# A change to a kernel

A Trainium2 kernel in raw Bass for eight cores. Each change is traced through the code before it is run; then its result is given, and at the end why.

## The inputs

From the reference program:

~~~python
D_MODEL = 1024
BATCH = 8
SEQ = 2048
DEPTH = 1
CHUNK = 64
D_PLE = 256
D_A = 512
H_A = 4
DK_A = D_A // H_A
DV_A = D_A // H_A
D_B = 512
H_B = 4
DK_B = (D_B // 2) // H_B
DV_B = D_B // H_B
GLA_RANK = 16
GLA_TAU = 16
NORM_EPS = 1e-6
IN_WIDTHS = (D_A, D_A, D_A, D_A,
             H_B * DK_B, H_B * DK_B, D_B, D_B,
             GLA_RANK,
             D_MODEL, D_MODEL)
D_IN = 4 * D_A + 2 * H_B * DK_B + 2 * D_B + GLA_RANK + 2 * D_MODEL
def setup_inputs(seed: int = 0) -> dict:
    key = jax.random.key(seed)
    ks = jax.random.split(key, 18)
    f32 = jnp.float32
    nrm = lambda k, shape, s: jax.random.normal(k, shape, f32) * s
    return {
        "x": nrm(ks[0], (BATCH, SEQ, D_MODEL), 1.0),
        "p": nrm(ks[1], (DEPTH, BATCH, SEQ, D_PLE), 1.0),
        "w_in": nrm(ks[2], (DEPTH, D_MODEL, D_IN), D_MODEL ** -0.5),
        "lb_logits": nrm(ks[3], (DEPTH + 1, D_A), 0.5),
        "w_gla_up": nrm(ks[4], (DEPTH, GLA_RANK, H_B * DK_B), GLA_RANK ** -0.5),
        "b_gla": nrm(ks[5], (DEPTH, H_B * DK_B), 0.1),
        "norm_pre": 1.0 + nrm(ks[6], (DEPTH, D_MODEL), 0.02),
        "norm_post": 1.0 + nrm(ks[7], (DEPTH, D_MODEL), 0.02),
        "head_norm_a": 1.0 + nrm(ks[8], (DEPTH, D_A), 0.02),
        "head_norm_b": 1.0 + nrm(ks[9], (DEPTH, D_B), 0.02),
        "w_branch_a": nrm(ks[10], (DEPTH, D_A, D_MODEL), D_A ** -0.5),
        "w_branch_b": nrm(ks[11], (DEPTH, D_B, D_MODEL), D_B ** -0.5),
        "w_out": nrm(ks[12], (DEPTH, D_MODEL, D_MODEL), D_MODEL ** -0.5),
        "w_ple": nrm(ks[13], (DEPTH, D_PLE, D_MODEL), D_PLE ** -0.5),
        "w_ple_gate": nrm(ks[14], (DEPTH, D_MODEL, D_MODEL), D_MODEL ** -0.5),
        "norm_ple": 1.0 + nrm(ks[15], (DEPTH, D_MODEL), 0.02),
    }
~~~

## The kernel

This version passes the check below. Parts that the changes do not touch are left out, as marked.

~~~python
import contextlib
import numpy as np
import concourse.bass as bass
import concourse.mybir as mybir
from concourse.alu_op_type import AluOpType as ALU
from concourse.bass_utils import run_bass_kernel_spmd
F32 = mybir.dt.float32
BF16 = mybir.dt.bfloat16
AF = mybir.ActivationFunctionType
T = 2048
D = 1024
NT = 16
NS = 4
DIN = 5648
EPS = 1e-6
class Arena:
    def __init__(self, nc, name, nbytes, ap=None):
        self.words = nbytes // 4
        if ap is None:
            self.t = nc.alloc_sbuf_tensor(name, [128, self.words], F32)
            self.ap = self.t.ap()
        else:
            self.ap = ap
        self.off = 0
        self.hi = 0
        self.last = (0, 0)
    def sub(self, rng):
        off, words = rng
        return Arena(None, None, words * 4, ap=self.ap[:, off:off + words])
    def mark(self):
        return self.off
    def reset(self, m):
        self.off = m
# ... lines 34 to 52 left out
def mm_acc(pe, out, pairs):
    n = len(pairs)
    for i, (l, r) in enumerate(pairs):
        ins = pe.matmul(out, lhsT=l, rhs=r, start=(i == 0), stop=(i == n - 1))
    return ins
def build_nc():
    nc = bass.Bass("TRN2", target_bir_lowering=False)
    def din(name, shape):
        return nc.dram_tensor(name, list(shape), F32, kind="ExternalInput").ap()
    x_d = din("x", [T, D])
    p_d = din("p", [T, 256])
    win_d = din("w_in", [D, DIN])
    wa_d = din("w_a", [512, D])
# ... lines 66 to 80 left out
    out_d = nc.dram_tensor("out", [T, D], F32, kind="ExternalOutput").ap()
# ... lines 82 to 87 left out
    with contextlib.ExitStack() as st:
        ar = Arena(nc, "arena", 206 * 1024)
        banks = [st.enter_context(nc.psum_tensor("bank%d" % i, [128, 512], F32)) for i in range(8)]
        def sem(name):
            return st.enter_context(nc.semaphore(name))
        def bankf(i):
            return banks[i][:]
        def bankb(i):
            return banks[i][:].bitcast(BF16)
# ... lines 97 to 131 left out
        st0 = [a0.alloc([4], F32) for _ in range(2)]
        tmp = [[ar.alloc([512], F32) for _ in range(6)] for _ in range(2)]
        qTs = [ar.alloc([4, 512], BF16) for _ in range(2)]
        kTs = [ar.alloc([4, 512], BF16) for _ in range(2)]
# ... lines 136 to 167 left out
        x1T = [ax.alloc([8, 128], BF16) for _ in range(2)]
        psb = [ax.alloc([256], F32) for _ in range(2)]
        pb = [ax.alloc([256], BF16) for _ in range(2)]
        pT = [ax.alloc([2, 128], BF16) for _ in range(2)]
        junkCs = [ao.alloc([512], BF16) for _ in range(4)]
# ... lines 173 to 183 left out
        d_xc = [sem("d_xc%d" % i) for i in range(2)]
        d_pc = [sem("d_pc%d" % i) for i in range(2)]
        d_out = [sem("d_out%d" % i) for i in range(2)]
        g_const, v_lbd, a_lbt, v_c, a_lnc, v_const = [
            sem(n) for n in ("g_const", "v_lbd", "a_lbt", "v_c", "a_lnc", "v_const")]
        a_xsq, a_xln, a_xrs, v_hb, p_htr, v_hT = [
            sem(n) for n in ("a_xsq", "a_xln", "a_xrs", "v_hb", "p_htr", "v_hT")]
        p_q, p_f, p_a16, p_z, a_aT, a_tq, a_tf, a_ln, a_E, a_N = [
            sem(n) for n in ("p_q", "p_f", "p_a16", "p_z", "a_aT", "a_tq", "a_tf", "a_ln", "a_E", "a_N")]
        v_sc, v_qg, v_ec, v_qT, v_kT, g_qz, g_kz = [
            sem(n) for n in ("v_sc", "v_qg", "v_ec", "v_qT", "v_kT", "g_qz", "g_kz")]
# ... lines 195 to 201 left out
        p_y, a_ysq, v_ys, v_ym, g_yr, v_yo, g_x1, a_x1b, p_xtr, a_x1T = [
            sem(n) for n in ("p_y", "a_ysq", "v_ys", "v_ym", "g_yr", "v_yo", "g_x1", "a_x1b", "p_xtr", "a_x1T")]
        g_pb, p_ptr, a_pT, p_e, a_esq, v_es, v_em, g_er, v_en, p_gt, a_gt, v_ge, v_out = [
            sem(n) for n in ("g_pb", "p_ptr", "a_pT", "p_e", "a_esq", "v_es", "v_em", "g_er", "v_en", "p_gt", "a_gt",
                             "v_ge", "v_out")]
        def blocks(S):
            return [4 * S + b for b in range(4)] if S < 4 else [16 + 2 * (S - 4) + b for b in range(2)]
        def block_of(j):
            return (j // 4, j % 4) if j < 16 else (4 + (j - 16) // 2, (j - 16) % 2)
        def ready(S):
            return blocks(S)[-1] + 1
        def prep_at(S, tt):
            if S + 1 < 4:
                return blocks(S + 1)[tt]
            if S + 1 < 8 and tt % 2 == 0:
                return blocks(S + 1)[tt // 2]
            return None
        def finished_at(S, tt):
            if S + 1 < 4:
                return blocks(S + 1)[tt - 1:tt + 1] if tt % 2 else []
            if S + 1 < 8:
                return [prep_at(S, tt)] if tt % 2 == 0 else []
            return []
        block = st.enter_context(nc.Block())
        @block.sync
        def _(sp):
            sp.dma_start(out=gpre_bc, in_=gpre_d.partition_broadcast(128).rearrange("p a b -> p (a b)")).then_inc(d_gpre, 16)
            sp.dma_start(out=xs[0], in_=x_d[0:128, :]).then_inc(d_x[0], 16)
            sp.dma_start(out=xs[1], in_=x_d[128:256, :]).then_inc(d_x[1], 16)
            sp.dma_start(out=xs[2], in_=x_d[256:384, :]).then_inc(d_x[2], 16)
            sp.dma_start(out=sm_lbl, in_=lbl_d).then_inc(d_lbl, 16)
            sp.dma_start(out=mask01, in_=mask01_d).then_inc(d_m01, 16)
            sp.dma_start(out=maskbd, in_=maskbd_d).then_inc(d_mbd, 16)
            sp.dma_start(out=hna, in_=hna_d).then_inc(d_hna, 16)
            sp.dma_start(out=hnb, in_=hnb_d).then_inc(d_hnb, 16)
            sp.dma_start(out=bgl, in_=bgl_d).then_inc(d_bgl, 16)
            for t in range(3, NT):
                sp.wait_ge(v_hb, t - 2)
                sp.dma_start(out=xs[t % 3], in_=x_d[t * 128:(t + 1) * 128, :]).then_inc(d_x[t % 3], 16)
            for k in range(8):
                if k >= 2:
                    if k % 2 == 0:
                        sp.wait_ge(g_wab, k // 2)
                    else:
                        sp.wait_ge(v_wab, k // 2)
                src = wa_v[:, k, :] if k < 4 else wb_v[:, k - 4, :]
                sp.dma_start(out=stage[k % 2], in_=src).then_inc(d_stg[k % 2], 16)
            sp.wait_ge(p_v, 32)
            sp.wait_ge(p_g, 32)
            sp.dma_start(out=gpost_bc, in_=gpost_d.partition_broadcast(128).rearrange("p a b -> p (a b)")).then_inc(d_gpost, 16)
            sp.wait_ge(v_on, 32)
            sp.wait_ge(g_on, 32)
            sp.wait_ge(g_Sb, 63)
            sp.wait_ge(a_oT, 32)
            sp.dma_start(out=gple_bc, in_=gple_d.partition_broadcast(128).rearrange("p a b -> p (a b)")).then_inc(d_gple, 16)
            sp.wait_ge(p_ob, 32)
            for t in range(NT):
                if t >= 2:
                    sp.wait_ge(v_out, 2 * (t - 1))
                    sp.dma_start(out=out_d[(t - 2) * 128:(t - 1) * 128, :], in_=yo[t % 2]).then_inc(d_out[t % 2], 16)
                    sp.wait_ge(g_pb, t - 1)
                sp.dma_start(out=xsC[t % 2], in_=x_d[t * 128:(t + 1) * 128, :]).then_inc(d_xc[t % 2], 16)
                sp.dma_start(out=psb[t % 2], in_=p_d[t * 128:(t + 1) * 128, :]).then_inc(d_pc[t % 2], 16)
            for t in range(NT - 2, NT):
                sp.wait_ge(v_out, 2 * (t + 1))
                sp.dma_start(out=out_d[t * 128:(t + 1) * 128, :], in_=yo[t % 2]).then_inc(d_out[t % 2], 16)
            sp.wait_ge(d_out[0], 16 * 8)
            sp.wait_ge(d_out[1], 16 * 8)
        @block.gpsimd
        def _(pool):
            pool.dma_start(out=ident, in_=ident_d).then_inc(d_ident, 16)
            pool.dma_start(out=wup[0:16, :], in_=wup_d).then_inc(d_wup, 16)
            pool.memset(epsc, EPS)
            pool.memset(onec, 1.0)
            pool.memset(nhalf, -0.5).then_inc(g_const, 1)
            for i in range(4):
                pool.dma_start(out=bufX[:, :, i * 512:(i + 1) * 512],
                               in_=win_v[:, :, i * 512:(i + 1) * 512]).then_inc(d_wA[i], 16)
            def pow_rstd(G):
                st4 = st4s[G % 2]
                pool.wait_ge(v_ms, G + 1)
                pool.tensor_tensor(out=st4[:, 8:12], in0=st4[:, 4:8], in1=nhalf[:, 0:4], op=ALU.pow).then_inc(g_pw, 1)
            def gate_o(G):
                pool.wait_ge(v_on, G + 1)
                pool.wait_ge(v_G, G + 1)
                if G >= 2:
                    pool.wait_ge(p_tro, G - 1)
                pool.tensor_tensor(out=onbs[G % 2], in0=on1.rearrange("p h c -> p (h c)"), in1=Gs[G % 2],
                                   op=ALU.mult).then_inc(g_on, 1)
            def state_out(S, tt, c):
                nblk = 4 if S < 4 else 2
                cg = 2 * (4 * S + tt) + c
                cl8 = 2 * tt + c
                pool.wait_ge(v_T, cg + 1)
                if cg >= 1:
                    pool.wait_ge(p_oi, cg)
                ebc = ecs[S % 3][:, 0:nblk, cl8:cl8 + 1].to_broadcast([128, nblk, 128])
                pool.tensor_tensor(out=Sbs[(cg + 1) % 2][:, 0:nblk, :], in0=Tts[cg % 2][:, 0:nblk, :], in1=ebc,
                                   op=ALU.mult).then_inc(g_Sb, 1)
            for S in range(8):
                for tt in range(4):
                    G = 4 * S + tt
                    if S == 1 and tt == 0:
                        pool.wait_ge(v_hT, NT)
                        for i, (c0_, w) in enumerate([(0, 512), (512, 512), (1024, 512), (1536, 16)]):
                            pool.dma_start(out=bufY[:, :, c0_:c0_ + w],
                                           in_=win_v[:, :, 2048 + c0_:2048 + c0_ + w]).then_inc(d_wB[i], 16)
                    if S == 3 and tt == 0:
                        pool.wait_ge(p_oi, 24)
                        pool.memset(qTs[0], 0.0).then_inc(g_qz, 1)
                    if S == 4 and tt == 0:
                        pool.wait_ge(p_oi, 32)
                        pool.memset(qTs[1], 0.0).then_inc(g_qz, 1)
                        pool.wait_ge(p_pst, 32)
                        for i in range(2):
                            pool.memset(kts[i], 0.0).then_inc(g_kz, 1)
                    if S == 5 and tt == 0:
                        for i in range(4):
                            pool.dma_start(out=bufX[:, :, i * 512:(i + 1) * 512],
# ... lines 321 to 328 left out
            gate_o(31)
            pool.wait_ge(v_const, 1)
            pool.wait_ge(p_v, 32)
            pool.wait_ge(p_g, 32)
            for k in range(0, 8, 2):
                pool.wait_ge(d_stg[0], 16 * (k // 2 + 1))
                sc = hna2[:, k:k + 1] if k < 4 else hnb2[:, k - 4:k - 3]
                pool.tensor_scalar(out=Wab[:, k, :], in0=stage[0], scalar1=sc, scalar2=0.0,
                                   op0=ALU.mult, op1=ALU.add).then_inc(g_wab, 1)
            def out_weights():
                for i in range(2):
                    pool.dma_start(out=Wout[:, :, i * 512:(i + 1) * 512],
                                   in_=wout_v[:, :, i * 512:(i + 1) * 512]).then_inc(d_wout[i], 16)
                pool.dma_start(out=Wple, in_=wple_v).then_inc(d_wple, 16)
            for u in range(32):
                s, fb = divmod(u, 8)
                if u == 0:
                    pool.wait_ge(p_tro, 32)
                    pool.wait_ge(p_pst, 64)
                    pool.wait_ge(v_on, 32)
                    pool.wait_ge(a_oT, 32)
                    out_weights()
                pool.wait_ge(v_ya, u + 1)
                pool.wait_ge(v_yb, u + 1)
                pool.tensor_tensor(out=ypT[:, fb, s * 512:(s + 1) * 512], in0=tas[u % 2], in1=tbs[u % 2],
                                   op=ALU.add).then_inc(g_yp, 1)
            pool.wait_ge(p_zb, 32)
            for i in range(2):
                pool.dma_start(out=Wg[:, :, i * 512:(i + 1) * 512],
                               in_=wg_v[:, :, i * 512:(i + 1) * 512]).then_inc(d_wg[i], 16)
            for t in range(NT):
                sl = t % 2
                sC = stC[sl]
                pool.wait_ge(d_pc[sl], 16 * (t // 2 + 1))
                if t >= 2:
                    pool.wait_ge(p_ptr, t - 1)
                pool.tensor_copy(out=pb[sl], in_=psb[sl]).then_inc(g_pb, 1)
                pool.wait_ge(v_ym, t + 1)
                pool.tensor_tensor(out=sC[:, 4:5], in0=sC[:, 3:4], in1=nhalf[:, 0:1], op=ALU.pow).then_inc(g_yr, 1)
                pool.wait_ge(v_em, t + 1)
                pool.tensor_tensor(out=sC[:, 12:13], in0=sC[:, 11:12], in1=nhalf[:, 0:1], op=ALU.pow).then_inc(g_er, 1)
                pool.wait_ge(v_yo, 2 * (t + 1))
                pool.wait_ge(d_xc[sl], 16 * (t // 2 + 1))
                pool.tensor_tensor(out=xsC[sl], in0=xsC[sl], in1=yo[sl], op=ALU.add).then_inc(g_x1, 1)
        @block.scalar
        def _(act):
            act.wait_ge(v_lbd, 1)
            act.activation(out=lbt, in_=lbd, func=AF.Tanh, scale=0.5).then_inc(a_lbt, 1)
            act.wait_ge(v_c, 1)
            act.activation(out=lnc1, in_=c1, func=AF.Ln).then_inc(a_lnc, 1)
            act.wait_ge(g_const, 1)
            for t in range(NT):
                s0 = st0[t % 2]
                act.wait_ge(d_x[t % 3], 16 * (t // 3 + 1))
                if t >= 1:
                    act.wait_ge(a_xsq, t)
                if t >= 2:
                    act.wait_ge(v_hb, t - 1)
                act.activation(out=junk0, in_=xs[t % 3], func=AF.Square, accum_out=s0[:, 0:1]).then_inc(a_xsq, 1)
                act.wait_ge(a_xsq, t + 1)
                act.activation(out=s0[:, 1:2], in_=s0[:, 0:1], func=AF.Ln, scale=1.0 / D,
                               bias=epsc[:, 0:1]).then_inc(a_xln, 1)
                act.wait_ge(a_xln, t + 1)
                act.activation(out=s0[:, 2:3], in_=s0[:, 1:2], func=AF.Exp, scale=-0.5).then_inc(a_xrs, 1)
            def gates_tanh(j):
                t1, t2 = tmp[j % 2][0:2]
                act.wait_ge(p_q, j + 1)
                if j >= 2:
                    act.wait_ge(v_qT, j - 1)
                    act.wait_ge(v_kT, j - 1)
                act.activation(out=t1, in_=bankf(0), func=AF.Tanh, scale=0.5).then_inc(a_tq, 1)
                act.wait_ge(p_f, j + 1)
                act.activation(out=t2, in_=bankf(1), func=AF.Tanh, scale=0.5).then_inc(a_tf, 1)
            def log_f(j):
                t2, t3 = tmp[j % 2][1:3]
                b = block_of(j)[1]
                act.wait_ge(a_tf, j + 1)
                if j >= 2:
                    act.wait_ge(v_sc, j - 1)
                act.wait_ge(v_c, 1)
                act.activation(out=t3, in_=t2, func=AF.Ln, scale=c1[:, b:b + 1], bias=c0[:, b:b + 1]).then_inc(a_ln, 1)
            def copy_aT(S):
                act.wait_ge(p_a16, S - 3)
                act.activation(out=aTs[S % 2][0:16, :], in_=bankf(4)[0:16, :], func=AF.Copy).then_inc(a_aT, 1)
            def gate_exp(j):
                t1 = tmp[j % 2][0]
                b = block_of(j)[1]
                act.wait_ge(p_z, j - 15)
                act.wait_ge(v_qT, j - 1)
                act.wait_ge(v_const, 1)
                act.activation(out=t1, in_=bankf(4), func=AF.Exp, scale=-1.0, bias=nbgl[:, b:b + 1]).then_inc(a_tf, 1)
            def log_alpha(j):
                t1, t3 = tmp[j % 2][0], tmp[j % 2][2]
                act.wait_ge(a_tf, j + 1)
                act.wait_ge(v_sc, j - 1)
                act.activation(out=t3, in_=t1, func=AF.Ln, bias=onec[:, 0:1]).then_inc(a_ln, 1)
            def decays(j):
                t4, Ebt, Enb = tmp[j % 2][3:6]
                b = block_of(j)[1]
                act.wait_ge(v_sc, j + 1)
                if j >= 2:
                    act.wait_ge(v_qT, j - 1)
                    act.wait_ge(v_kT, j - 1)
                if j < 16:
                    act.activation(out=Ebt, in_=t4, func=AF.Exp).then_inc(a_E, 1)
                    act.activation(out=Enb, in_=t4, func=AF.Exp, scale=-1.0, bias=lnc1[:, b:b + 1]).then_inc(a_N, 1)
                else:
                    act.activation(out=Ebt, in_=t4, func=AF.Exp, scale=-1.0 / 16).then_inc(a_E, 1)
                    act.activation(out=Enb, in_=t4, func=AF.Exp, scale=1.0 / 16).then_inc(a_N, 1)
            def copy_v(G):
                act.wait_ge(p_v, G + 1)
                if G >= 2:
                    act.wait_ge(p_pst, 2 * (G - 1))
                act.activation(out=vbfs[G % 2], in_=bankf(2), func=AF.Copy).then_inc(a_v, 1)
            def tanh_g(G):
                act.wait_ge(p_g, G + 1)
                if G >= 2:
                    act.wait_ge(v_G, G - 1)
                act.activation(out=tgs[G % 2], in_=bankf(2), func=AF.Tanh, scale=0.5).then_inc(a_tg, 1)
            def copy_kt(S, G):
                kt = kts[G % 2]
                nblk = 4 if S < 4 else 2
                tpk = bankb(3)[:, 0:nblk * 128].rearrange("p (b c) -> p b c", b=nblk)
                act.wait_ge(p_trk, G + 1)
                if G >= 2:
                    act.wait_ge(p_pst, 2 * (G - 1))
                if S < 4:
                    act.activation(out=kt, in_=tpk, func=AF.Copy).then_inc(a_kt, 1)
                else:
                    act.wait_ge(g_kz, 2)
                    ktv = kt.rearrange("p (b h) c -> p b h c", h=2)
                    act.activation(out=ktv[:, :, 0, 0:64], in_=tpk[:, :, 0:64], func=AF.Copy)
                    act.activation(out=ktv[:, :, 1, 64:128], in_=tpk[:, :, 64:128], func=AF.Copy).then_inc(a_kt, 1)
            def squares_o(G):
                op_ = bankf(5).rearrange("p (h c) -> p h c", h=4)
                st4 = st4s[G % 2]
                act.wait_ge(p_oi, 2 * G + 2)
                if G >= 1:
                    act.wait_ge(a_sq, G)
                if G >= 2:
                    act.wait_ge(v_ms, G - 1)
                for h in range(4):
                    ins = act.activation(out=junk4[:, h, :], in_=op_[:, h, :], func=AF.Square,
                                         accum_out=st4[:, h:h + 1])
                ins.then_inc(a_sq, 1)
            def copy_oT(G):
                oT = oTa if G < 16 else oTb
                tl = slice((G % 16) * 128, (G % 16 + 1) * 128)
                tpo = bankb(7)[:, 512:1024].rearrange("p (b c) -> p b c", b=4)
                act.wait_ge(p_tro, G + 1)
                act.activation(out=oT[:, :, tl], in_=tpo, func=AF.Copy).then_inc(a_oT, 1)
            act.wait_ge(a_lnc, 1)
            for j0 in (0, 2):
                gates_tanh(j0)
                gates_tanh(j0 + 1)
                log_f(j0)
                log_f(j0 + 1)
                decays(j0)
                decays(j0 + 1)
            for S in range(8):
                for tt in range(4):
                    G = 4 * S + tt
                    j = prep_at(S, tt)
                    if S >= 3 and S < 7 and tt == 0:
                        copy_aT(S + 1)
                    if G > 0:
                        squares_o(G - 1)
                    copy_v(G)
                    copy_kt(S, G)
                    if j is not None and j < 16:
                        gates_tanh(j)
                    if j is not None and j >= 16:
                        gate_exp(j)
                    tanh_g(G)
                    for i in finished_at(S, tt):
                        if i < 16:
                            log_f(i)
                        else:
                            log_alpha(i)
                    for i in finished_at(S, tt):
                        decays(i)
                    if G > 0:
                        copy_oT(G - 1)
            squares_o(31)
            copy_oT(31)
            act.wait_ge(g_on, 32)
            act.wait_ge(p_tro, 32)
            for u in range(32):
                b0 = 4 * (u % 2)
                act.wait_ge(p_za, u + 1)
                if u >= 2:
                    act.wait_ge(g_yp, u - 1)
                act.activation(out=tas[u % 2], in_=bankf(b0), func=AF.Sigmoid).then_inc(a_za, 1)
                act.wait_ge(p_zb, u + 1)
                act.activation(out=tbs[u % 2], in_=bankf(b0 + 1), func=AF.Sigmoid).then_inc(a_zb, 1)
            def cast_x1(t):
                act.wait_ge(g_x1, t + 1)
                if t >= 2:
                    act.wait_ge(p_xtr, t - 1)
                act.activation(out=x1b[t % 2], in_=xsC[t % 2], func=AF.Copy).then_inc(a_x1b, 1)
            def gate_rows(t):
                act.wait_ge(p_xtr, t + 1)
                if t >= 2:
                    act.wait_ge(p_gt, 2 * (t - 1))
                act.activation(out=x1T[t % 2], in_=bankb(7).rearrange("p (k c) -> p k c", k=8),
                               func=AF.Copy).then_inc(a_x1T, 1)
                for hf in range(2):
                    act.wait_ge(p_gt, 2 * t + hf + 1)
                    if t >= 2:
                        act.wait_ge(v_ge, 2 * (t - 2) + hf + 1)
                    act.activation(out=tgC[t % 2][:, hf * 512:(hf + 1) * 512], in_=bankf(hf),
                                   func=AF.Sigmoid).then_inc(a_gt, 1)
            for t in range(NT):
                sl = t % 2
                sC = stC[sl]
                if t > 0:
                    cast_x1(t - 1)
                for hf in range(2):
# ... lines 547 to 549 left out
                    if t >= 2:
                        act.wait_ge(v_ys, t - 1)
                    act.activation(out=junkCs[hf], in_=bankf(4 + hf), func=AF.Square,
                                   accum_out=sC[:, hf:hf + 1]).then_inc(a_ysq, 1)
                act.wait_ge(p_ptr, t + 1)
                if t >= 2:
                    act.wait_ge(p_e, 2 * (t - 1))
                act.activation(out=pT[sl], in_=bankb(6)[:, 0:256].rearrange("p (k c) -> p k c", k=2),
                               func=AF.Copy).then_inc(a_pT, 1)
                for hf in range(2):
                    act.wait_ge(p_e, 2 * t + hf + 1)
                    if t >= 1:
                        act.wait_ge(a_esq, 2 * t - 1 + hf)
                    if t >= 2:
                        act.wait_ge(v_es, t - 1)
                    act.activation(out=junkCs[2 + hf], in_=bankf(2 + hf), func=AF.Square,
                                   accum_out=sC[:, 8 + hf:9 + hf]).then_inc(a_esq, 1)
                if t > 0:
                    gate_rows(t - 1)
            cast_x1(NT - 1)
            gate_rows(NT - 1)
        @block.vector
        def _(dve):
            dve.wait_ge(d_lbl, 16)
            dve.tensor_tensor(out=lbd, in0=sm_lbl[:, 0:4], in1=sm_lbl[:, 4:8], op=ALU.subtract).then_inc(v_lbd, 1)
            dve.wait_ge(a_lbt, 1)
            dve.tensor_scalar(out=c0, in0=lbt, scalar1=0.25, scalar2=0.75, op0=ALU.mult, op1=ALU.add)
            dve.tensor_scalar(out=c1, in0=lbt, scalar1=-0.25, scalar2=0.25, op0=ALU.mult,
                              op1=ALU.add).then_inc(v_c, 1)
            dve.wait_ge(d_bgl, 16)
            dve.tensor_scalar(out=nbgl, in0=bgl, scalar1=-1.0, scalar2=None, op0=ALU.mult)
            dve.wait_ge(d_hna, 16)
            dve.tensor_scalar(out=hna2, in0=hna, scalar1=0.5, scalar2=None, op0=ALU.mult)
            dve.wait_ge(d_hnb, 16)
            dve.tensor_scalar(out=hnb2, in0=hnb, scalar1=0.5, scalar2=None, op0=ALU.mult).then_inc(v_const, 1)
            def copy_hT(t):
                dve.wait_ge(p_htr, t + 1)
                dve.tensor_copy(out=hT[:, :, t * 128:(t + 1) * 128],
                                in_=bankb(6 + t % 2).rearrange("p (k c) -> p k c", k=8)).then_inc(v_hT, 1)
            dve.wait_ge(d_gpre, 16)
            for t in range(NT):
                dve.wait_ge(a_xrs, t + 1)
                if t >= 2:
                    dve.wait_ge(p_htr, t - 1)
                dve.scalar_tensor_tensor(out=hb[t % 2], in0=xs[t % 3], scalar=st0[t % 2][:, 2:3], in1=gpre_bc,
                                         op0=ALU.mult, op1=ALU.mult).then_inc(v_hb, 1)
                if t >= 1:
                    copy_hT(t - 1)
            copy_hT(NT - 1)
            def silu_q(j):
                t1 = tmp[j % 2][0]
                dve.wait_ge(a_tq, j + 1)
                dve.scalar_tensor_tensor(out=t1, in0=t1, scalar=1.0, in1=bankf(0), op0=ALU.add,
                                         op1=ALU.mult).then_inc(v_qg, 1)
            def scan(j):
                t3, t4 = tmp[j % 2][2:4]
                dve.wait_ge(a_ln, j + 1)
                if j >= 2:
                    dve.wait_ge(a_N, j - 1)
                dve.tensor_tensor_scan(out=t4, data0=mask01, data1=t3, initial=0.0, op0=ALU.mult,
                                       op1=ALU.add).then_inc(v_sc, 1)
            def q_and_k(j):
                S, b = block_of(j)
                t1, t2, t3, t4, Ebt, Enb = tmp[j % 2]
                qT, kT = qTs[S % 2], kTs[S % 2]
                dve.wait_ge(a_E, j + 1)
# ... lines 616 to 622 left out
                if j < 16:
                    dve.wait_ge(v_qg, j + 1)
                    dve.scalar_tensor_tensor(out=qT[:, b, :], in0=t1, scalar=-0.5 * 128 ** -0.5, in1=Ebt,
                                             op0=ALU.mult, op1=ALU.mult).then_inc(v_qT, 1)
                    dve.wait_ge(a_N, j + 1)
                    dve.scalar_tensor_tensor(out=kT[:, b, :], in0=t2, scalar=-1.0, in1=Enb, op0=ALU.add,
                                             op1=ALU.mult).then_inc(v_kT, 1)
                else:
                    dve.wait_ge(p_q, j + 1)
                    dve.wait_ge(g_qz, min(S - 3, 2))
                    dve.scalar_tensor_tensor(out=qT[0:64, 2 * b, :], in0=bankf(0)[0:64, :], scalar=64 ** -0.5,
                                             in1=Ebt[0:64, :], op0=ALU.mult, op1=ALU.mult)
                    dve.scalar_tensor_tensor(out=qT[64:128, 2 * b + 1, :], in0=bankf(0)[64:128, :],
                                             scalar=64 ** -0.5, in1=Ebt[64:128, :], op0=ALU.mult,
                                             op1=ALU.mult).then_inc(v_qT, 1)
                    dve.wait_ge(p_f, j + 1)
                    dve.wait_ge(a_N, j + 1)
                    dve.tensor_tensor(out=kT[:, b, :], in0=bankf(1), in1=Enb, op=ALU.mult).then_inc(v_kT, 1)
            def mask_scores(G):
                scp = bankf(4).rearrange("p (h c) -> p h c", h=4)
                dve.wait_ge(p_sc, G + 1)
                if G >= 2:
                    dve.wait_ge(p_oi, 2 * (G - 1))
                dve.tensor_tensor(out=smks[G % 2], in0=scp, in1=maskbd.unsqueeze(1).to_broadcast([128, 4, 128]),
                                  op=ALU.mult).then_inc(v_smk, 1)
            def silu_g(G):
                dve.wait_ge(a_tg, G + 1)
                if G >= 2:
                    dve.wait_ge(g_on, G - 1)
                dve.scalar_tensor_tensor(out=Gs[G % 2], in0=tgs[G % 2], scalar=1.0, in1=bankf(2), op0=ALU.add,
                                         op1=ALU.mult).then_inc(v_G, 1)
            def state(S, tt, c):
                nblk = 4 if S < 4 else 2
# ... lines 656 to 670 left out
                for b in range(nblk):
                    ins = dve.scalar_tensor_tensor(out=Tts[cg % 2][:, b, :], in0=Tts[(cg + 1) % 2][:, b, :],
                                                   scalar=ecp[:, b, pcol:pcol + 1], in1=pp[:, b, :], op0=ALU.mult,
                                                   op1=ALU.add)
                ins.then_inc(v_T, 1)
            def mean_sq(G):
                st4 = st4s[G % 2]
                dve.wait_ge(a_sq, G + 1)
                if G >= 2:
                    dve.wait_ge(v_on, G - 1)
                dve.tensor_scalar(out=st4[:, 4:8], in0=st4[:, 0:4], scalar1=1.0 / 128, scalar2=EPS, op0=ALU.mult,
                                  op1=ALU.add).then_inc(v_ms, 1)
            def norm_o(G):
                st4 = st4s[G % 2]
                dve.wait_ge(g_pw, G + 1)
                if G >= 1:
                    dve.wait_ge(g_on, G)
                dve.tensor_tensor(out=on1, in0=bankf(5).rearrange("p (h c) -> p h c", h=4),
                                  in1=st4[:, 8:12].unsqueeze(2).to_broadcast([128, 4, 128]),
                                  op=ALU.mult).then_inc(v_on, 1)
            dve.wait_ge(d_m01, 16)
            dve.wait_ge(d_mbd, 16)
            for j0 in (0, 2):
                silu_q(j0)
                silu_q(j0 + 1)
                scan(j0)
                scan(j0 + 1)
                q_and_k(j0)
                q_and_k(j0 + 1)
            for S in range(8):
                for tt in range(4):
                    G = 4 * S + tt
# ... lines 703 to 706 left out
                    if G > 0:
                        norm_o(G - 1)
                    if j is not None and j < 16:
                        silu_q(j)
                    silu_g(G)
# ... lines 712 to 722 left out
            for k in range(1, 8, 2):
                dve.wait_ge(d_stg[1], 16 * (k // 2 + 1))
                sc = hna2[:, k:k + 1] if k < 4 else hnb2[:, k - 4:k - 3]
                dve.tensor_scalar(out=Wab[:, k, :], in0=stage[1], scalar1=sc, scalar2=None,
                                  op0=ALU.mult).then_inc(v_wab, 1)
            for u in range(32):
                b0 = 4 * (u % 2)
                dve.wait_ge(a_za, u + 1)
                dve.wait_ge(p_oa, u + 1)
                dve.tensor_tensor(out=tas[u % 2], in0=tas[u % 2], in1=bankf(b0 + 2), op=ALU.mult).then_inc(v_ya, 1)
                dve.wait_ge(a_zb, u + 1)
                dve.wait_ge(p_ob, u + 1)
                dve.tensor_tensor(out=tbs[u % 2], in0=tbs[u % 2], in1=bankf(b0 + 3), op=ALU.mult).then_inc(v_yb, 1)
            def gated_rows(t):
                sl = t % 2
                for hf in range(2):
                    hs = slice(hf * 512, (hf + 1) * 512)
                    dve.wait_ge(a_gt, 2 * t + hf + 1)
                    dve.wait_ge(v_en, 2 * t + hf + 1)
                    dve.tensor_tensor(out=en[sl][:, hs], in0=tgC[sl][:, hs], in1=en[sl][:, hs],
                                      op=ALU.mult).then_inc(v_ge, 1)
                    dve.wait_ge(v_ge, 2 * t + hf + 1)
                    dve.wait_ge(g_x1, t + 1)
                    dve.tensor_tensor(out=yo[sl][:, hs], in0=en[sl][:, hs], in1=xsC[sl][:, hs],
                                      op=ALU.add).then_inc(v_out, 1)
            dve.wait_ge(d_gpost, 16)
            dve.wait_ge(d_gple, 16)
            dve.wait_ge(p_ob, 32)
            for t in range(NT):
                sl = t % 2
                sC = stC[sl]
                dve.wait_ge(a_ysq, 2 * (t + 1))
                dve.tensor_tensor(out=sC[:, 2:3], in0=sC[:, 0:1], in1=sC[:, 1:2], op=ALU.add).then_inc(v_ys, 1)
                dve.wait_ge(v_ys, t + 1)
                dve.tensor_scalar(out=sC[:, 3:4], in0=sC[:, 2:3], scalar1=1.0 / D, scalar2=EPS, op0=ALU.mult,
                                  op1=ALU.add).then_inc(v_ym, 1)
                dve.wait_ge(a_esq, 2 * (t + 1))
                dve.tensor_tensor(out=sC[:, 10:11], in0=sC[:, 8:9], in1=sC[:, 9:10], op=ALU.add).then_inc(v_es, 1)
                dve.wait_ge(v_es, t + 1)
                dve.tensor_scalar(out=sC[:, 11:12], in0=sC[:, 10:11], scalar1=1.0 / D, scalar2=EPS, op0=ALU.mult,
                                  op1=ALU.add).then_inc(v_em, 1)
                for hf in range(2):
                    hs = slice(hf * 512, (hf + 1) * 512)
                    dve.wait_ge(g_yr, t + 1)
                    if t >= 2:
                        dve.wait_ge(d_out[sl], 16 * (t // 2))
                    dve.scalar_tensor_tensor(out=yo[sl][:, hs], in0=bankf(4 + hf), scalar=sC[:, 4:5],
                                             in1=gpost_bc[:, hs], op0=ALU.mult, op1=ALU.mult).then_inc(v_yo, 1)
                for hf in range(2):
                    hs = slice(hf * 512, (hf + 1) * 512)
                    dve.wait_ge(g_er, t + 1)
                    if t >= 2:
                        dve.wait_ge(v_out, 2 * (t - 2) + hf + 1)
                    dve.scalar_tensor_tensor(out=en[sl][:, hs], in0=bankf(2 + hf), scalar=sC[:, 12:13],
                                             in1=gple_bc[:, hs], op0=ALU.mult, op1=ALU.mult).then_inc(v_en, 1)
                if t > 0:
                    gated_rows(t - 1)
            gated_rows(NT - 1)
        @block.tensor
        def _(pe):
            pe.wait_ge(d_ident, 16)
            for t in range(NT):
                tpb = bankb(6 + t % 2).rearrange("p (k c) -> p k c", k=8)
                pe.wait_ge(v_hb, t + 1)
                if t >= 2:
                    pe.wait_ge(v_hT, t - 1)
                for k in range(8):
                    ins = pe.transpose(out=tpb[:, k, :], in_=hb[t % 2][:, k * 128:(k + 1) * 128], identity=ident)
                ins.then_inc(p_htr, 1)
            def cols(S):
                return (0, 512, 1024, 1536, bufX) if S < 4 else (0, 256, 512, 1024, bufY)
            def q_proj(j):
                S, b = block_of(j)
                c, W = cols(S)[0] + b * 128, cols(S)[4]
                tok = slice((S % 4) * 512, (S % 4 + 1) * 512)
                if j < 16:
                    pe.wait_ge(v_hT, 4 * (S + 1))
                    pe.wait_ge(d_wA[0], 16)
                    if j >= 1:
# ... lines 802 to 807 left out
            def f_proj(j):
# ... lines 809 to 815 left out
                else:
                    pe.wait_ge(d_wB[0], 16)
                    pe.wait_ge(a_tf, 16)
                    pe.wait_ge(v_kT, j)
                mm_acc(pe, bankf(1), [(W[:, k, c:c + 128], hT[:, k, tok]) for k in range(8)]).then_inc(p_f, 1)
            def a16_proj(S):
                tok = slice((S % 4) * 512, (S % 4 + 1) * 512)
                pe.wait_ge(d_wB[3], 16)
                pe.wait_ge(v_smk, 4 * (S - 1))
                mm_acc(pe, bankf(4)[0:16, :], [(bufY[:, k, 1536:1552], hT[:, k, tok])
                                               for k in range(8)]).then_inc(p_a16, 1)
            def z_proj(j):
                S, b = block_of(j)
                pe.wait_ge(a_aT, S - 3)
                pe.wait_ge(d_wup, 16)
                if b == 0:
                    pe.wait_ge(v_smk, 4 * (S - 1) + 1)
                else:
                    pe.wait_ge(v_smk, 4 * (S - 1) + 3)
                pe.matmul(bankf(4), lhsT=wup[0:16, b * 128:(b + 1) * 128], rhs=aTs[S % 2][0:16, :], start=True,
                          stop=True).then_inc(p_z, 1)
            def v_proj(S, G):
                c, W = cols(S)[2], cols(S)[4]
                tl = slice((G % 16) * 128, (G % 16 + 1) * 128)
                pe.wait_ge(d_wA[2] if S < 4 else d_wB[1], 16)
                if G >= 1:
                    pe.wait_ge(v_G, G)
                mm_acc(pe, bankf(2), [(hT[:, k, tl], W[:, k, c:c + 512]) for k in range(8)]).then_inc(p_v, 1)
            def g_proj(S, G):
                c, W = cols(S)[3], cols(S)[4]
                tl = slice((G % 16) * 128, (G % 16 + 1) * 128)
                pe.wait_ge(d_wA[3] if S < 4 else d_wB[2], 16)
                pe.wait_ge(a_v, G + 1)
                mm_acc(pe, bankf(2), [(hT[:, k, tl], W[:, k, c:c + 512]) for k in range(8)]).then_inc(p_g, 1)
            def k_rows(S, tt):
                G = 4 * S + tt
                nblk = 4 if S < 4 else 2
                tl = slice(tt * 128, (tt + 1) * 128)
                tpk = bankb(3)[:, 0:nblk * 128].rearrange("p (b c) -> p b c", b=nblk)
                pe.wait_ge(v_kT, ready(S))
                if G >= 1:
                    pe.wait_ge(a_kt, G)
                for b in range(nblk):
                    ins = pe.transpose(out=tpk[:, b, :], in_=kTs[S % 2][:, b, tl], identity=ident)
                ins.then_inc(p_trk, 1)
            def scores(S, tt):
                G = 4 * S + tt
# ... lines 863 to 875 left out
            def o_intra(S, tt):
                G = 4 * S + tt
                op_ = bankf(5).rearrange("p (h c) -> p h c", h=4)
                pe.wait_ge(v_smk, G + 1)
                pe.wait_ge(a_v, G + 1)
                if G >= 1:
                    pe.wait_ge(v_on, G)
                for h in range(4):
                    ins = pe.matmul(op_[:, h, :], lhsT=smks[G % 2][:, h, :], rhs=vbfs[G % 2][:, h * 128:(h + 1) * 128],
                                    start=(h == 0), stop=False, skip_group_check=True)
                if G % 16 == 0:
                    ins.then_inc(p_oi, 1)
            def o_inter(S, tt, c):
                G = 4 * S + tt
# ... lines 890 to 896 left out
                for h in range(4):
                    b = h if S < 4 else h // 2
                    ins = pe.matmul(op_[pr, h, :], lhsT=qTs[S % 2][:, h, cl], rhs=Sbs[cg % 2][:, b, :], start=False,
                                    stop=(c == 1 and h == 3), skip_group_check=True)
                ins.then_inc(p_oi, 1)
            def state(S, tt, c):
                G = 4 * S + tt
# ... lines 904 to 915 left out
            def o_cols(G):
                tpo = bankb(7)[:, 512:1024].rearrange("p (b c) -> p b c", b=4)
                pe.wait_ge(g_on, G + 1)
                if G >= 1:
                    pe.wait_ge(a_oT, G)
                for h in range(4):
                    ins = pe.transpose(out=tpo[:, h, :], in_=onbs[G % 2][:, h * 128:(h + 1) * 128], identity=ident)
                ins.then_inc(p_tro, 1)
            def a16_before(S, tt):
                return min(S - 2, 4)
            def gate_logits_before(S, tt):
                return 2 * (S - 3) + (tt + 1) // 2 if S < 7 else 8
# ... lines 928 to 930 left out
            for S in range(8):
                for tt in range(4):
                    G = 4 * S + tt
                    j = prep_at(S, tt)
                    if S >= 3 and S < 7 and tt == 0:
                        a16_proj(S + 1)
                    v_proj(S, G)
                    k_rows(S, tt)
                    scores(S, tt)
                    if j is not None:
                        q_proj(j)
                        if j >= 16:
# ... lines 943 to 946 left out
                    state(S, tt, 0)
                    if j is not None:
                        f_proj(j)
                    if G > 0:
# ... lines 951 to 954 left out
            for u in range(32):
# ... lines 956 to 959 left out
                if u == 0:
                    pe.wait_ge(a_tq, 16)
                if u == 1:
                    pe.wait_ge(v_smk, 32)
# ... lines 964 to 987 left out
            def gate_proj(t):
                sl = t % 2
                tpx = bankb(7).rearrange("p (k c) -> p k c", k=8)
                pe.wait_ge(a_x1b, t + 1)
                if t >= 1:
                    pe.wait_ge(a_x1T, t)
                for k in range(8):
                    ins = pe.transpose(out=tpx[:, k, :], in_=x1b[sl][:, k * 128:(k + 1) * 128], identity=ident)
                ins.then_inc(p_xtr, 1)
                for hf in range(2):
# ... lines 998 to 1005 left out
            for t in range(NT):
# ... lines 1007 to 1014 left out
                tpp = bankb(6)[:, 0:256].rearrange("p (k c) -> p k c", k=2)
                pe.wait_ge(g_pb, t + 1)
                if t >= 1:
                    pe.wait_ge(a_pT, t)
                for k in range(2):
                    ins = pe.transpose(out=tpp[:, k, :], in_=pb[sl][:, k * 128:(k + 1) * 128], identity=ident)
                ins.then_inc(p_ptr, 1)
                for hf in range(2):
                    pe.wait_ge(a_pT, t + 1)
# ... lines 1024 to 1032 left out
def _consts():
    ident = np.eye(128, dtype=np.float32)
    j = np.arange(128)[:, None]
    i = np.arange(128)[None, :]
    maskbd = ((j <= i) & ((j // 64) == (i // 64))).astype(np.float32)
    m01 = np.ones((128, 512), np.float32)
    m01[:, ::64] = 0.0
    return ident, maskbd, m01
# ... lines 1041 to 1073 left out
_NC_CACHE = {}
def kernel(x, p, w_in, lb_logits, w_gla_up, b_gla, norm_pre, norm_post, head_norm_a, head_norm_b,
           w_branch_a, w_branch_b, w_out, w_ple, w_ple_gate, norm_ple):
    in_maps = make_in_maps(x, p, w_in, lb_logits, w_gla_up, b_gla, norm_pre, norm_post, head_norm_a, head_norm_b,
                           w_branch_a, w_branch_b, w_out, w_ple, w_ple_gate, norm_ple)
    if "nc" not in _NC_CACHE:
        _NC_CACHE["nc"] = build_nc()
    nc = _NC_CACHE["nc"]
    res = run_bass_kernel_spmd(nc, in_maps, core_ids=list(range(8)))
    out = np.stack([np.asarray(r["out"]) for r in res.results], axis=0).astype(np.float32)
    return out
~~~

## The check

Each version is built for the chip and then run in the instruction-level simulator with its race detector on. The run must end, and the outputs must be finite and agree with the reference within bounds. A version can fail by a data race, a semaphore race, a deadlock, NaN or inf, wrong values, a read of memory that it has not written, or a refusal by the build. The simulator fills memory that was never written with NaN and refuses most reads of bytes that still belong to an earlier tile.

## Change 1, to the kernel above

~~~diff
--- before.py
+++ after.py
@@ -356,15 +356,19 @@
             for i in range(2):
                 pool.dma_start(out=Wg[:, :, i * 512:(i + 1) * 512],
                                in_=wg_v[:, :, i * 512:(i + 1) * 512]).then_inc(d_wg[i], 16)
+            def cast_p(t):
+                pool.wait_ge(d_pc[t % 2], 16 * (t // 2 + 1))
+                if t >= 2:
+                    pool.wait_ge(p_ptr, t - 1)
+                pool.tensor_copy(out=pb[t % 2], in_=psb[t % 2]).then_inc(g_pb, 1)
+            cast_p(0)
             for t in range(NT):
                 sl = t % 2
                 sC = stC[sl]
-                pool.wait_ge(d_pc[sl], 16 * (t // 2 + 1))
-                if t >= 2:
-                    pool.wait_ge(p_ptr, t - 1)
-                pool.tensor_copy(out=pb[sl], in_=psb[sl]).then_inc(g_pb, 1)
                 pool.wait_ge(v_ym, t + 1)
                 pool.tensor_tensor(out=sC[:, 4:5], in0=sC[:, 3:4], in1=nhalf[:, 0:1], op=ALU.pow).then_inc(g_yr, 1)
+                if t + 1 < NT:
+                    cast_p(t + 1)
                 pool.wait_ge(v_em, t + 1)
                 pool.tensor_tensor(out=sC[:, 12:13], in0=sC[:, 11:12], in1=nhalf[:, 0:1], op=ALU.pow).then_inc(g_er, 1)
                 pool.wait_ge(v_yo, 2 * (t + 1))
@@ -390,14 +394,17 @@
                                bias=epsc[:, 0:1]).then_inc(a_xln, 1)
                 act.wait_ge(a_xln, t + 1)
                 act.activation(out=s0[:, 2:3], in_=s0[:, 1:2], func=AF.Exp, scale=-0.5).then_inc(a_xrs, 1)
-            def gates_tanh(j):
-                t1, t2 = tmp[j % 2][0:2]
+            def tanh_q(j):
+                t1 = tmp[j % 2][0]
                 act.wait_ge(p_q, j + 1)
                 if j >= 2:
                     act.wait_ge(v_qT, j - 1)
+                act.activation(out=t1, in_=bankf(0), func=AF.Tanh, scale=0.5).then_inc(a_tq, 1)
+            def tanh_f(j):
+                t2 = tmp[j % 2][1]
+                act.wait_ge(p_f, j + 1)
+                if j >= 2:
                     act.wait_ge(v_kT, j - 1)
-                act.activation(out=t1, in_=bankf(0), func=AF.Tanh, scale=0.5).then_inc(a_tq, 1)
-                act.wait_ge(p_f, j + 1)
                 act.activation(out=t2, in_=bankf(1), func=AF.Tanh, scale=0.5).then_inc(a_tf, 1)
             def log_f(j):
                 t2, t3 = tmp[j % 2][1:3]
@@ -479,8 +486,10 @@
                 act.activation(out=oT[:, :, tl], in_=tpo, func=AF.Copy).then_inc(a_oT, 1)
             act.wait_ge(a_lnc, 1)
             for j0 in (0, 2):
-                gates_tanh(j0)
-                gates_tanh(j0 + 1)
+                tanh_q(j0)
+                tanh_f(j0)
+                tanh_q(j0 + 1)
+                tanh_f(j0 + 1)
                 log_f(j0)
                 log_f(j0 + 1)
                 decays(j0)
@@ -496,10 +505,12 @@
                     copy_v(G)
                     copy_kt(S, G)
                     if j is not None and j < 16:
-                        gates_tanh(j)
+                        tanh_q(j)
                     if j is not None and j >= 16:
                         gate_exp(j)
                     tanh_g(G)
+                    if j is not None and j < 16:
+                        tanh_f(j)
                     for i in finished_at(S, tt):
                         if i < 16:
                             log_f(i)
@@ -756,11 +767,6 @@
                 dve.wait_ge(v_ys, t + 1)
                 dve.tensor_scalar(out=sC[:, 3:4], in0=sC[:, 2:3], scalar1=1.0 / D, scalar2=EPS, op0=ALU.mult,
                                   op1=ALU.add).then_inc(v_ym, 1)
-                dve.wait_ge(a_esq, 2 * (t + 1))
-                dve.tensor_tensor(out=sC[:, 10:11], in0=sC[:, 8:9], in1=sC[:, 9:10], op=ALU.add).then_inc(v_es, 1)
-                dve.wait_ge(v_es, t + 1)
-                dve.tensor_scalar(out=sC[:, 11:12], in0=sC[:, 10:11], scalar1=1.0 / D, scalar2=EPS, op0=ALU.mult,
-                                  op1=ALU.add).then_inc(v_em, 1)
                 for hf in range(2):
                     hs = slice(hf * 512, (hf + 1) * 512)
                     dve.wait_ge(g_yr, t + 1)
@@ -768,6 +774,11 @@
                         dve.wait_ge(d_out[sl], 16 * (t // 2))
                     dve.scalar_tensor_tensor(out=yo[sl][:, hs], in0=bankf(4 + hf), scalar=sC[:, 4:5],
                                              in1=gpost_bc[:, hs], op0=ALU.mult, op1=ALU.mult).then_inc(v_yo, 1)
+                dve.wait_ge(a_esq, 2 * (t + 1))
+                dve.tensor_tensor(out=sC[:, 10:11], in0=sC[:, 8:9], in1=sC[:, 9:10], op=ALU.add).then_inc(v_es, 1)
+                dve.wait_ge(v_es, t + 1)
+                dve.tensor_scalar(out=sC[:, 11:12], in0=sC[:, 10:11], scalar1=1.0 / D, scalar2=EPS, op0=ALU.mult,
+                                  op1=ALU.add).then_inc(v_em, 1)
                 for hf in range(2):
                     hs = slice(hf * 512, (hf + 1) * 512)
                     dve.wait_ge(g_er, t + 1)
~~~

### Trace

1. The diff, hunk by hunk.
 - Pool, last phase: the cast of `psb[t % 2]` into `pb[t % 2]` becomes `cast_p(t)`. `cast_p(0)` runs before the loop, and `cast_p(t + 1)` runs inside trip t, between the `g_yr` and `v_em` lines. Semaphores `d_pc`, `p_ptr`, `g_pb`.
 - Act: `gates_tanh` is split into `tanh_q` (bank 0, t1, `a_tq`) and `tanh_f` (bank 1, t2, `a_tf`). The `v_kT` wait goes with `tanh_f`.
 - Act prologue: the same four calls in the same order.
 - Act main loop: `tanh_q(j)` before `tanh_g(G)`, `tanh_f(j)` after it.
 - DVE, last phase: the `a_esq`/`v_es`/`v_em` block moves below the two `yo` writes. Columns 8 to 12 of `sC`, banks 2 to 5.

2. Act split, tmp reuse. Old `gates_tanh(j)` waited for `v_qT >= j-1` and `v_kT >= j-1` before writing t1. New `tanh_q` waits only for `v_qT`. Does anything under `v_kT` read t1? In `q_and_k`, t1 is read by the `v_qT` instruction and t2 by the `v_kT` instruction. For j = 2, `v_qT >= 1` means that the slot-0 read of t1 is complete. t2 is written only in `tanh_f`, which still holds `v_kT >= j-1`. The other reader of t2 is `log_f(j-2)`, on Act itself; the `v_kT` increment of j-2 waits for `a_N`, which follows `v_sc` and `a_ln` of j-2. Both buffers are covered.

3. Act split, ordering. `tanh_f(j)` now sits behind `tanh_g(G)`, which waits `p_g >= G+1` and `v_G >= G-1`. Could `p_g` depend on `a_tf` of this same j? `g_proj` waits only for its weights and `a_v >= G+1`, and `copy_v(G)` precedes on Act. `f_proj(j)` is issued after `state(S, tt, 0)`; part of its body is left out. In the old order Act waited `p_f` before `tanh_g`, so `f_proj(j)` could not have needed `a_tg` of this G, and the new order asks for no more of PE. On DVE, `silu_q(j)` comes before `silu_g(G)` and needs only `a_tq`, which is still issued before `tanh_g`. `log_f(i)` comes after `tanh_f(j)` in the same trip and waits `a_tf >= i+1`; with tt odd, `finished_at` gives [j-1, j], both already issued. No cycle is seen here.

4. Semaphore `a_tf`: `tanh_f` increments it for j < 16 and `gate_exp` for j >= 16, all on Act and in j order. PE's `wait_ge(a_tf, 16)` meets the same sixteenth increment as before. Closed.

5. DVE move, data. `yo` reads `sC[:, 4:5]` behind `g_yr >= t+1`, and pool makes that increment after `v_ym >= t+1`, which DVE still issues first. Columns 10 and 11 keep their waits `a_esq >= 2(t+1)` and `v_es >= t+1`. Act's `wait_ge(v_es, t - 1)` refers to trips two back, so a later `v_es` only delays it. DVE's remaining order in trip t is: ys, ym, yo (needs `g_yr`), es, em, en (needs `g_er`), then `gated_rows(t-1)`.

6. Pool move, data. The cast of t+1 waits `d_pc[(t+1) % 2] >= 16((t+1)//2 + 1)`, and for t+1 >= 2 it waits `p_ptr >= t`. These guard the read of `psb` and the overwrite of `pb`. The operands are the same SBUF tiles as before, so legality is unchanged. Who fills `psb` for t+1, and when?

7. The producer is SP. For t' >= 2 it runs `sp.wait_ge(v_out, 2 * (t' - 1))`, stores `yo`, runs `sp.wait_ge(g_pb, t' - 1)`, then loads `xsC` and `psb`. Trips 0 and 1 load without a `v_out` wait. So `d_pc[0]` reaches 32 only after `v_out >= 2`, that is, after both halves of `gated_rows(0)`.

8. Pool trip t = 0. `cast_p(0)`: `d_pc[0] >= 16`, met. `g_yr` becomes 1. `cast_p(1)`: `d_pc[1] >= 16`, met by SP trip 1. Then `v_em >= 1`, `g_er` becomes 1, and `v_yo >= 2` gives `g_x1` = 1. DVE trip 0 finishes without calling `gated_rows`, so `v_out` stays 0.

9. Pool trip t = 1. `v_ym >= 2` is met, and `g_yr` becomes 2. Then `cast_p(2)` waits `d_pc[0] >= 16 * 2 = 32`. By step 7 this needs `v_out >= 2`.

10. Where does `v_out` reach 2? Its only printed increments are in `gated_rows`. `gated_rows(0)` is called at the end of DVE trip t = 1 (`if t > 0: gated_rows(t - 1)`). Before that call, trip 1 executes `dve.wait_ge(g_er, t + 1)`, so `g_er >= 2`, for the `en` writes. The second `g_er` increment is pool's `tensor_tensor` of trip 1, placed after `cast_p(2)` in pool's program.

11. The ring: pool at `cast_p(2)` waits for the SP load of tile 2; SP waits for `v_out >= 2`; DVE reaches that only after `g_er >= 2`; pool issues that increment only after `cast_p(2)`. A wait on an engine's queue holds all that follows on it; the Trainium skill's PSUM page calls the GpSimdE and VectorE queues strict FIFO. Can anything else raise `d_pc[0]`? It is incremented only by the printed SP loads. Could SP run ahead? No, its trip 2 stands at the `v_out` wait before issuing the load.

12. Comparison with the old order: pool cast tile 2 at the start of trip 2, after issuing `g_er` = 2 in trip 1, so DVE could finish `gated_rows(0)`, which also needs `g_x1 >= 1` and `a_gt`. Those are available, so the ring was open there. The move closes it. A middle trip, t = 7, has the same shape: `cast_p(8)` needs `v_out >= 14`, hence `gated_rows(6)` in DVE trip 7, behind `g_er >= 8`.

13. Weighing. The Act split and the DVE move show no fault on the printed lines, and partly hidden PE bodies do not alter that. The pool move creates a cyclic wait in trip 1 of the last phase, certain on every schedule and independent of timing. No earlier race was found. The forecast is that pool, SP and DVE stop waiting on each other and the run does not end.

Verdict before the run: it deadlocks (chance of passing: 3 in 100).

### Result

The version deadlocked.

~~~text
DeadlockException: Deadlock detected!
simulate(): machine quiescent with 5 timeline(s) still parked — deadlock:
  Core 0: DVE waits for PL, PL waits for SP, SP waits for DVE.
  Core 0: DVE is stuck at I-4018 (EventSemaphore, just before kernel.py:787): g_er (Sem216) is 1 and must be >= 2. PL I-724 (TensorTensor, kernel.py:373) would add 1, but comes 4 instructions after I-720, where PL is stuck; 14 more instructions would add to it.
  Core 0: PL is stuck at I-720 (EventSemaphore, just before kernel.py:363): d_pc0 (Sem135) is 16 and must be >= 32. SP I-113 (DMACopy, kernel.py:264) would add 16, but comes 4 instructions after I-109, where SP is stuck; 6 more instructions would add to it.
  Core 0: SP is stuck at I-109 (EventSemaphore, just before kernel.py:261): v_out (Sem221) is 0 and must be >= 2. DVE I-4027 (TensorTensor, kernel.py:757) would add 1, but comes 9 instructions after I-4018, where DVE is stuck; 31 more instructions would add to it.
  Core 0: ACT is stuck at I-2123 (EventSemaphore, just before kernel.py:539): g_x1 (Sem205) is 1 and must be >= 2. PL I-727 (TensorTensor, kernel.py:376) would add 1, but comes 7 instructions after I-720, where PL is stuck; 14 more instructions would add to it.
  Core 0: PE is stuck at I-8399 (EventSemaphore, just before kernel.py:1031): g_pb (Sem209) is 2 and must be >= 3. PL I-722 (TensorCopy, kernel.py:363) would add 1, but comes 2 instructions after I-720, where PL is stuck; 13 more instructions would add to it.
~~~

## Trying a fix

Steps 9 to 11 found this ring: PL at I-720 has d_pc0 16 of 32, SP at I-109 has v_out 0 of 2, DVE at I-4018 has g_er 1 of 2. The repair must issue g_er before cast_p(t + 1), which may still precede the v_yo wait.

~~~diff
--- before.py
+++ after.py
@@ -368,8 +368,8 @@
                 pool.wait_ge(v_ym, t + 1)
                 pool.tensor_tensor(out=sC[:, 4:5], in0=sC[:, 3:4], in1=nhalf[:, 0:1], op=ALU.pow).then_inc(g_yr, 1)
+                pool.wait_ge(v_em, t + 1)
+                pool.tensor_tensor(out=sC[:, 12:13], in0=sC[:, 11:12], in1=nhalf[:, 0:1], op=ALU.pow).then_inc(g_er, 1)
                 if t + 1 < NT:
                     cast_p(t + 1)
-                pool.wait_ge(v_em, t + 1)
-                pool.tensor_tensor(out=sC[:, 12:13], in0=sC[:, 11:12], in1=nhalf[:, 0:1], op=ALU.pow).then_inc(g_er, 1)
                 pool.wait_ge(v_yo, 2 * (t + 1))
                 pool.wait_ge(d_xc[sl], 16 * (t // 2 + 1))
~~~

In trip t, cast_p(t + 1) needs v_out >= 2t, from gated_rows(t - 1). That needs g_er >= t + 1 and g_x1 >= t, both now issued earlier, and a_gt, whose printed chain needs only g_x1 >= t and g_pb >= t + 1. The new risk is that g_x1 of trip t waits for the cast, yet its printed users belong to trip t + 1. Left-out PE lines or a race still hidden remain a small risk. Chance of passing: 91 in 100.

The patched version passed the check.

The pass confirms that with `g_er` issued before `cast_p(t + 1)` the ring is gone and no second fault shows; the patched version was not run on a chip. It cures the fault, keeping the cast before the `v_yo` wait but no longer before `v_em`. The "must" before the patch is too strict: by the printed waits, loading `psb` on SP ahead of the `v_out` wait, behind its `g_pb` wait, would also open this ring. The forecast's "needs only" omits `v_es >= t - 1`, behind DVE's `g_yr >= t - 1`; Pool issued that earlier. The `p_gt` link guessed at left-out PE lines.

## Why change 1 failed

The rule is that a queue may not wait for something that another queue can supply only after an increment standing later in the first queue. Before the change Pool issued `g_er` of trip 1 ahead of the cast of tile 2, with the same SP lines, so the ring was open.

A stuck wait holds everything behind it. For DVE and Pool this rests on the Trainium skill's PSUM page, which calls the VectorE and GpSimdE queues strict FIFO; for SP it rests on the message, which places the load behind the stuck wait. A chip should hang too, since no wait in the ring can be met; that was not run.

The trace in hindsight. The forecast was right. Steps 9 to 11 decided it: the wait for 32, the source of `v_out`, and the ring through `g_er`. They hold, and the middle trip of step 12 recounts correctly: `cast_p(8)` needs the SP load behind `v_out` >= 14, and `gated_rows(6)` brings it to 2 × 7 = 14.

Step 3 rested partly on the left-out bodies of `f_proj` and `state`, argued from the old wait order. The patched version keeps the Act split and the DVE move, so its pass settles those doubts in the simulator. The trace named no second fault.

To carry over. When a prefetch for the next tile is moved ahead of an increment on the same engine, follow its wait back through the loading queue, and check that no earlier wait on that queue needs the increment now placed behind it.
